# A change to a kernel

A Trainium2 kernel in raw Bass. Each change is traced through the code before it is run; then its result is given, and at the end why.

## The inputs

From the reference program:

~~~python
D_MODEL = 1024
BATCH = 1
SEQ = 256
DEPTH = 2
EXPAND = 2
MIX_W = EXPAND * D_MODEL
A_W = MIX_W // 2
B_W = MIX_W - A_W
POOL_WINDOWS = (2, 4, 8, 16)
POOL_GROUPS = len(POOL_WINDOWS)
POOL_CH = A_W // POOL_GROUPS
CONV_K = 31
IN0_W = A_W + 2 * B_W + MIX_W
HEAD_DIM = 64
N_HEADS = D_MODEL // HEAD_DIM
ATT_W = N_HEADS * HEAD_DIM
IN1_W = 4 * ATT_W
MOBA_BLOCK = 256
MOBA_TOPK = 3
Q_CHUNK = 32
N_EVEN = (DEPTH + 1) // 2
N_ODD = DEPTH // 2
EPS = 1e-6
kernel_name = "hybrid_pool_conformer_moba_block"
_drawn_inputs = setup_inputs
def setup_inputs(seed: int = 0) -> dict:
    key = jax.random.key(seed)
    ks = jax.random.split(key, 20)
    f32 = jnp.float32
    nrm = lambda k, shape, scale: jax.random.normal(k, shape, f32) * scale
    return {
        "x": nrm(ks[0], (BATCH, SEQ, D_MODEL), 1.0),
        "norm0_g": 1.0 + nrm(ks[1], (N_EVEN, D_MODEL), 0.05),
        "w_in0": nrm(ks[2], (N_EVEN, D_MODEL, IN0_W), D_MODEL ** -0.5),
        "pool_w": nrm(ks[3], (N_EVEN, POOL_GROUPS, POOL_CH, POOL_CH), POOL_CH ** -0.5),
        "pool_scale": 1.0 + nrm(ks[4], (N_EVEN, A_W), 0.1),
        "conv_w": nrm(ks[5], (N_EVEN, CONV_K, B_W), CONV_K ** -0.5),
        "conv_b": nrm(ks[6], (N_EVEN, B_W), 0.02),
        "cnorm_g": 1.0 + nrm(ks[7], (N_EVEN, B_W), 0.05),
        "cnorm_b": nrm(ks[8], (N_EVEN, B_W), 0.02),
        "w_out0": nrm(ks[9], (N_EVEN, MIX_W, D_MODEL), 0.5 * MIX_W ** -0.5),
        "norm1_g": 1.0 + nrm(ks[10], (N_ODD, D_MODEL), 0.05),
        "w_in1": nrm(ks[11], (N_ODD, D_MODEL, IN1_W), D_MODEL ** -0.5),
        "q_norm_g": 1.0 + nrm(ks[12], (N_ODD, HEAD_DIM), 0.05),
        "k_norm_g": 1.0 + nrm(ks[13], (N_ODD, HEAD_DIM), 0.05),
        "w_out1": nrm(ks[14], (N_ODD, ATT_W, D_MODEL), 0.5 * ATT_W ** -0.5),
    }
def setup_inputs(seed=0):
    import zlib
    import numpy as np
    out = dict(_drawn_inputs(seed))
    spreads = {}
    factors = {'norm0_g': 3.293,
     'pool_scale': 3.115,
     'conv_b': 8.0,
     'cnorm_g': 7.703,
     'cnorm_b': 8.0,
     'norm1_g': 6.1,
     'q_norm_g': 8.0,
     'k_norm_g': 8.0}
    for name, (base, spread) in spreads.items():
        noise = np.random.default_rng([zlib.crc32(name.encode()), seed]).standard_normal(out[name].shape)
        drawn = base * np.exp(spread * noise) if base else spread * noise
        out[name] = __import__('jax').numpy.asarray(drawn.astype(out[name].dtype))
    for name, factor in factors.items():
        out[name] = (out[name] * factor).astype(out[name].dtype)
    return out
~~~

## The kernel

This version passes the check below. Parts that the changes do not touch are left out, as marked.

~~~python
from contextlib import ExitStack
import concourse.bass as bass
from concourse import mybir
F32 = mybir.dt.float32
F32R = mybir.dt.float32r
ALU = mybir.AluOpType
ACT = mybir.ActivationFunctionType
AX_X = mybir.AxisListType.X
P = 128
S = 256
D = 1024
KD = D // P
TT = S // P
HEADS, DH = 16, 64
TAPS = 31
PAD = TAPS - 1
EPS = 1e-6
UNIT = 2048
UC = UNIT // KD
WINDOWS = (2, 4, 8, 16)
APAD = 16
FAR = 1.0e30
BG = [2 * i for i in range(4)]
BV = [2 * i + 1 for i in range(4)]
A = [8 + g for g in range(4)]
ZB = [12 + i for i in range(4)]
PW = 16
ZA = [17 + i for i in range(4)]
# ... lines 29 to 43 stand in the diff
NV = CW + KD * TAPS
IC = 0
DIST = IC + 4 * 15
IDN = DIST + 384
QSC = IDN + P
NC = QSC + KD
# ... lines 50 to 65 stand in the diff
BUILD = range(2, 8)
PER_BUILD = 6
LEAD = 6
PRODUCTS = 4
LAST_PRODUCT = ZA[0] - 1
def conv_order():
    first = [(g, k) for g in (0, 2) for k in range(1, TAPS)]
    second = [(g, k) for g in (1, 3) for k in range(1, TAPS)]
# ... lines 74 to 77 left out
def conv_plan():
    plan, last, used, count, rest = {}, {}, [], 0, conv_order()
    for n in range(BV[1], OA[0] + 1):
        plan[n] = []
        budget = LONG_SLOT if n in (A[2] + 1, ZB[0] + 1) else SLOT
        while rest and (budget > 0 or n == OA[0]):
            g, k = rest[0]
            tiles = CONV_GROUPS[g]
            pair = tiles[0] // 2
# ... lines 87 to 105 left out
EARLY = (BG[0], BV[0]), (Z1[0], Z1[1])
def hybrid_trunk(nc, xT, w, vec, const, out):
    with ExitStack() as ctx:
        def sb(name, shape, dt=F32):
            return ctx.enter_context(nc.sbuf_tensor(name, shape, dt))
        def sem(name):
            return ctx.enter_context(nc.semaphore(name))
# ... lines 113 to 126 stand in the diff
        u_lo = sb("u_lo", [P, PAD + S], F32R)
        root = sb("root", [P, S])
        rinv = sb("rinv", [P, S])
        V_ = sb("params", [P, NV])
        C_ = sb("consts", [P, NC])
        ones = sb("ones", [P, P])
        eps = sb("eps", [P, 1])
        primed = sb("primed", [P, 8])
        mhalf = sb("mhalf", [P, 8])
        qscale = sb("qscale", [P, KD])
        ident = C_[:, IDN:IDN + P]
        dist = C_[:, DIST:DIST + 384]
        scratch = sb("scratch", [P, 12800])
        at = 0
        def part(n):
            nonlocal at
            v = scratch[:, at:at + n]
            at += n
            return v
# ... lines 146 to 149 left out
        SG = part(2 * S)
        AP = part(2 * (APAD + S)).rearrange("p (c t) -> p c t", c=2)
        W1 = part(2 * (APAD + S)).rearrange("p (c t) -> p c t", c=2)
        W2 = part(2 * (APAD + S)).rearrange("p (c t) -> p c t", c=2)
        FX = part(2 * 15).rearrange("p (c t) -> p c t", c=2)
        assert at <= 12800
        PR = SZ[:, 0:KD, :]
# ... lines 157 to 166 stand in the diff
        pT = part(2 * 384).rearrange("p (b c) -> p b c", b=2)
        oz = part(2 * S).rearrange("p (b c) -> p b c", b=2)
        ss = part(2 * 8).rearrange("p (b c) -> p b c", b=2)
        sr = part(2 * 8).rearrange("p (b c) -> p b c", b=2)
        si = part(2 * 8).rearrange("p (b c) -> p b c", b=2)
        nmax = part(2 * 2).rearrange("p (b c) -> p b c", b=2)
        den = part(2 * 2).rearrange("p (b c) -> p b c", b=2)
        rden = part(2 * 2).rearrange("p (b c) -> p b c", b=2)
        assert at <= 12800
        bank = [ctx.enter_context(nc.psum_tensor(f"bank{i}", [P, 512], F32)) for i in range(8)]
        TR, SC, PV = bank[4], (bank[5], bank[6]), bank[7]
        x_in = [sem(f"x_in{i}") for i in range(2)]
        vec_in, const_in, stored = sem("vec_in"), sem("const_in"), sem("stored")
        raw_in = [sem(f"raw_in{i}") for i in range(RAW)]
        ones_set, pads_set, qs_set = sem("ones_set"), sem("pads_set"), sem("qs_set")
        hi_cut, lo_cut = sem("hi_cut"), sem("lo_cut")
        unit_done = sem("unit_done")
# ... lines 184 to 199 left out
        sz1_ready = sem("sz1_ready")
        qk_sq, qk_ss, qk_sr, qk_si, qk_normed = (
            sem("qk_sq"), sem("qk_ss"), sem("qk_sr"), sem("qk_si"), sem("qk_normed"))
        qk_turned, qk_out, v_out = sem("qk_turned"), sem("qk_out"), sem("v_out")
        scored, neg_ready, exped, rden_ready, prob_ready = (
            sem("scored"), sem("neg_ready"), sem("exped"), sem("rden_ready"), sem("prob_ready"))
        p_turned, p_out, pv_done, oz_ready, ozhi_ready, ozlo_ready = (
            sem("p_turned"), sem("p_out"), sem("pv_done"), sem("oz_ready"), sem("ozhi_ready"), sem("ozlo_ready"))
        block = ctx.enter_context(nc.Block())
        def diagonals(k):
            pair = (ya_hi, ya_lo) if k < CONV_CUT else (yb_hi, yb_lo)
            c, a = (k % CONV_CUT) // 2, P * (k % 2)
            return [t[:, c, a:a + P] for t in pair]
        def column(c, n=1):
            return V_[:, c:c + n]
        def halves(t, slot, half):
            return t[:, slot, half * (UNIT // 2):(half + 1) * (UNIT // 2)]
        @block.sync
        def _(sp):
            for i in range(2):
                sp.dma_start(X[:, 4 * i:4 * i + 4, :], xT[:, 4 * i:4 * i + 4, :]).then_inc(x_in[i], 16)
            for n in range(NU):
                m = n - RAW
                if m >= 0:
                    if m in NATIVE:
# ... lines 225 to 231 stand in the diff
                sp.wait_ge(x_updated, 4 + m + 1)
                sp.dma_start(out[:, 2 * m:2 * m + 2, :], X[:, 2 * m:2 * m + 2, :]).then_inc(stored, 16)
            sp.wait_ge(stored, 64)
        @block.gpsimd
        def _(pool):
            nc.gpsimd.memset(ones[:, :], 1.0 / D).then_inc(ones_set, 1)
# ... lines 238 to 246 left out
            for r in range(8):
                pool.wait_ge(qk_ss, r + 1)
                nc.gpsimd.tensor_scalar(sr[:, r % 2, :], ss[:, r % 2, :], EPS, None, ALU.add).then_inc(qk_sr, 1)
                pool.wait_ge(qk_sr, r + 1)
                nc.gpsimd.tensor_tensor(si[:, r % 2, :], sr[:, r % 2, :], mhalf[:, :], ALU.pow).then_inc(qk_si, 1)
        @block.scalar
        def _(act):
# ... lines 254 to 265 stand in the diff
                act.wait_ge(rms_sum, n)
                nc.scalar.activation(root[:, :], source[:, 0:S], ACT.Sqrt, bias=eps[:, 0:1]).then_inc(root_ready, 1)
            primings = 0
            def prime(func):
                nonlocal primings
                nc.scalar.activation(primed[:, primings:primings + 1], eps[:, :], func)
                primings += 1
            def high_h(step, m):
                act.wait_ge(h_ready, 4 * step + m + 1)
                to = h_hi if step % 2 else ya_hi
                nc.scalar.copy(to[:, 2 * m:2 * m + 2, :], H[:, 2 * m:2 * m + 2, :]).then_inc(hhi_ready, 1)
# ... lines 277 to 289 left out
            nc.scalar.copy(taps_hi[:, :], column(CW + TAPS * CONV_PE, TAPS)).then_inc(taps_cut, 1)
# ... lines 291 to 297 left out
            def build_diagonals(first, last):
                for k in range(first, min(last, TAPS)):
                    for part, t in zip(diagonals(k), (taps_hi, taps_lo)):
                        nc.scalar.mul(part, ident, t[:, k:k + 1].bitcast(F32)).then_inc(diag_ready, 1)
            for n in range(1, OA[0] + 1):
                if n + 2 != CUTS[2]:
                    cut_hi(n + 2)
                if n in BUILD:
                    if n == BUILD[0]:
                        act.wait_ge(taps_cut, 2)
                        act.wait_ge(const_in, 16)
                        act.wait_ge(unit_done, BV[0] + 1)
# ... lines 310 to 312 left out
                if n - 1 in ZA:
                    i = n - 1 - ZA[0]
                    if OA[i] not in NATIVE:
                        act.wait_ge(ya_ready, i + 1)
                        nc.scalar.copy(ya_hi[:, 2 * i:2 * i + 2, :], SZ[:, 2 * i:2 * i + 2, :]).then_inc(yahi_ready, 1)
                if n in ZB:
# ... lines 319 to 322 left out
                    nc.scalar.copy(yb_hi[:, 2 * g:2 * g + 2, :], YP[:, 2 * g:2 * g + 2, :]).then_inc(phi_ready, 1)
                for tiles, k, product, _, _ in CONV_PLAN.get(n, ()):
                    if product is None:
                        continue
                    if product >= PRODUCTS:
                        act.wait_ge(tap, PRODUCT_USED[product - PRODUCTS])
# ... lines 329 to 332 left out
                if n in BG:
                    i = n // 2
                    act.wait_ge(unit_done, n + 1)
                    if i >= 1:
                        act.wait_ge(u_ready, i)
                    nc.scalar.activation(SG[:, :], bank[n % 4][:, :], ACT.Sigmoid).then_inc(sig_ready, 1)
                if n in BG[1:] or n == A[0]:
                    for c in (n - 2, n - 1):
                        if c == n - 2:
                            act.wait_ge(u_ready, n // 2)
                        if c == CONV_PE:
                            nc.scalar.copy(u_hi[:, :], U[:, c, :]).then_inc(uhi_ready, 1)
                        else:
                            nc.scalar.activation(V[:, c, :], U[:, c, 0:S], ACT.Identity, bias=column(CB + c),
                                                 scale=column(CW + TAPS * c)).then_inc(first_tap, 1)
                if n in A:
                    g = n - A[0]
                    act.wait_ge(unit_done, n + 1)
# ... lines 351 to 354 left out
                    nc.scalar.copy(AP[:, :, APAD:APAD + S],
                                   bank[n % 4][:, :].rearrange("p (c t) -> p c t", c=2)).then_inc(a_ready, 1)
                if n in ZB or n in ZA:
                    i = n - ZB[0] if n in ZB else n - ZA[0]
                    c = (KD if n in ZB else 0) + 2 * i
                    act.wait_ge(unit_done, n + 1)
                    nc.scalar.activation(SZ[:, c:c + 2, :], bank[n % 4][:, :].rearrange("p (c t) -> p c t", c=2),
                                         ACT.Silu).then_inc(sz_ready, 1)
                if n == ZB[1]:
                    act.wait_ge(conv_done, 2)
                    nc.scalar.activation(V[:, CONV_PE, :], bank[5][:, 0:S], ACT.Identity,
                                         bias=column(CB + CONV_PE)).then_inc(conv_out, 1)
                if n == PW:
                    act.wait_ge(unit_done, n + 1)
                    act.wait_ge(plo_ready, 4)
                    for e in range(KD):
                        nc.scalar.mul(YP[:, e, :], bank[4 + e // 2][:, S * (e % 2):S * (e % 2) + S],
                                      column(PS + e)).then_inc(yp_ready, 1)
# ... lines 373 to 381 left out
            for m in range(5):
                for c in (2 * m, 2 * m + 1) if m < 4 else ():
                    act.wait_ge(normed, m + 1)
                    nc.scalar.activation(V[:, c, :], V[:, c, :], ACT.Silu, bias=column(CBETA + c),
                                         scale=column(CG + c)).then_inc(swished, 1)
                if m >= 1 and OB[m - 1] not in NATIVE:
                    act.wait_ge(yb_ready, m)
                    nc.scalar.copy(yb_hi[:, 2 * m - 2:2 * m, :], SZ[:, KD + 2 * m - 2:KD + 2 * m, :]).then_inc(ybhi_ready, 1)
# ... lines 390 to 402 left out
            def head_exp(h):
                for t, (a, b) in enumerate(((0, 128), (128, 384))):
                    act.wait_ge(neg_ready, 2 * h + t + 1)
                    if h >= 2 and t == 0:
                        act.wait_ge(p_turned, h - 1)
                    nc.scalar.activation(prob[:, h % 2, a:b], neg[:, h % 2, a:b], ACT.Exp, scale=-1.0,
                                         bias=nmax[:, h % 2, t:t + 1],
                                         accum_out=den[:, h % 2, t:t + 1]).then_inc(exped, 1)
            def head_turn_out(h):
                act.wait_ge(p_turned, h + 1)
                if h >= 2:
                    act.wait_ge(pv_done, h - 1)
                nc.scalar.copy(pT[:, h % 2, :], TR[:, 0:384]).then_inc(p_out, 1)
# ... lines 416 to 434 stand in the diff
                to = SZ1[:, 2 * i:2 * i + 2, :]
                if n in EARLY[1]:
                    late_gate(1, i, to, ACT.Silu, sz1_ready)
                else:
# ... lines 439 to 485 stand in the diff
                if n >= NU or n in NATIVE:
                    return
# ... lines 488 to 495 stand in the diff
                last.then_inc(h_ready, 1)
            def low_h(step, m):
                dve.wait_ge(hhi_ready, 4 * step + m + 1)
                hi, lo = (h_hi, h_lo) if step % 2 else (ya_hi, ya_lo)
                nc.vector.tensor_tensor(lo[:, 2 * m:2 * m + 2, :], H[:, 2 * m:2 * m + 2, :],
                                        hi[:, 2 * m:2 * m + 2, :].bitcast(F32), ALU.subtract).then_inc(hlo_ready, 1)
# ... lines 502 to 519 left out
            def over_rms(layer):
                if layer == 0:
                    dve.wait_ge(unit_done, BG[0] + 1)
# ... lines 523 to 529 left out
            def scale_late(layer, i, dst):
                n = EARLY[layer][i]
                dve.wait_ge(unit_done, n + 1)
                nc.vector.tensor_tensor(dst, bank[n % 4][:, :].rearrange("p (c t) -> p c t", c=2),
                                        rinv[:, :].unsqueeze(1).to_broadcast([P, 2, S]), ALU.mult).then_inc(late, 1)
# ... lines 535 to 545 left out
            nc.vector.tensor_tensor(taps_lo[:, :], column(CW + TAPS * CONV_PE, TAPS), taps_hi[:, :].bitcast(F32),
                                    ALU.subtract).then_inc(taps_cut, 1)
# ... lines 548 to 551 left out
            def window_sums(g):
                width = WINDOWS[g]
                dve.wait_ge(a_ready, g + 1)
                src = AP
                count = sum(lv + 2 for lv in range(g))
                for lv in range(g + 1):
# ... lines 558 to 562 left out
                    nc.vector.tensor_tensor(dst[:, :, lo:APAD + S], src[:, :, lo:APAD + S],
                                            src[:, :, lo - shift:APAD + S - shift], ALU.add).then_inc(win, 1)
                    src = dst
# ... lines 566 to 572 left out
                nc.vector.tensor_tensor(FX[:, :, 0:F], src[:, :, APAD:APAD + F], inv, ALU.mult).then_inc(win, 1)
                dve.wait_ge(win, count + g + 2)
                nc.vector.tensor_tensor(YP[:, 2 * g:2 * g + 2, 0:F], FX[:, :, 0:F], AP[:, :, APAD:APAD + F],
                                        ALU.subtract).then_inc(pooled, 1)
# ... lines 577 to 599 left out
            for n in range(1, OA[0] + 1):
# ... lines 601 to 634 left out
                if m in ZA and OA[i] not in NATIVE:
                    dve.wait_ge(yahi_ready, pairs_cut(OA, i + 1))
                    nc.vector.tensor_tensor(ya_lo[:, 2 * i:2 * i + 2, :], SZ[:, 2 * i:2 * i + 2, :],
                                            ya_hi[:, 2 * i:2 * i + 2, :].bitcast(F32), ALU.subtract).then_inc(yalo_ready, 1)
# ... lines 639 to 642 left out
            def normalise(m):
                nc.vector.tensor_tensor(V[:, 2 * m:2 * m + 2, :], V[:, 2 * m:2 * m + 2, :],
                                        rinv[:, :].unsqueeze(1).to_broadcast([P, 2, S]), ALU.mult).then_inc(normed, 1)
# ... lines 646 to 649 left out
            def low_yb(m):
                if OB[m] in NATIVE:
                    return
                dve.wait_ge(ybhi_ready, pairs_cut(OB, m + 1))
                nc.vector.tensor_tensor(yb_lo[:, 2 * m:2 * m + 2, :], SZ[:, KD + 2 * m:KD + 2 * m + 2, :],
                                        yb_hi[:, 2 * m:2 * m + 2, :].bitcast(F32), ALU.subtract).then_inc(yblo_ready, 1)
# ... lines 656 to 671 left out
            def residual(m, layer):
                if m < 3:
                    dve.wait_ge(bank_closed, 3 * layer + m + 1)
                else:
                    dve.wait_ge(unit_done, (Z1[0], NU)[layer])
# ... lines 677 to 693 left out
            def head_bias(h):
                slope = 2.0 ** (-8.0 * (h + 1) / HEADS)
                dve.wait_ge(scored, h + 1)
                if h >= 2:
                    dve.wait_ge(exped, 2 * h - 2)
                for t, (a, b) in enumerate(((0, 128), (128, 384))):
                    nc.vector.tensor_tensor_reduce(neg[:, h % 2, a:b], dist[:, a:b], SC[h % 2][:, a:b], slope, 3.0e38,
                                                   ALU.add, ALU.min,
                                                   nmax[:, h % 2, t:t + 1]).then_inc(neg_ready, 1)
            def head_scale(h):
                dve.wait_ge(exped, 2 * h + 2)
                nc.vector.reciprocal(rden[:, h % 2, :], den[:, h % 2, :]).then_inc(rden_ready, 1)
                dve.wait_ge(rden_ready, h + 1)
                for t, (a, b) in enumerate(((0, 128), (128, 384))):
                    nc.vector.tensor_scalar(prob[:, h % 2, a:b], prob[:, h % 2, a:b], rden[:, h % 2, t:t + 1], None,
                                            ALU.mult).then_inc(prob_ready, 1)
            def heads_gate(pair):
                dve.wait_ge(pv_done, 2 * pair + 2)
                if pair >= 2:
                    dve.wait_ge(ozlo_ready, pair - 1)
                    dve.wait_ge(ozhi_ready, pair - 1)
                if pair == 0:
                    dve.wait_ge(sz1_ready, 4)
                nc.vector.tensor_tensor(oz[:, pair % 2, :], PV[:, 0:S], SZ1[:, pair, :], ALU.mult).then_inc(oz_ready, 1)
            def heads_lo(pair):
# ... lines 719 to 774 stand in the diff
        def _(pe):
            def product(dst, stationary, moving, start, stop):
                (wh, wl), (ah, al) = stationary, moving
                nc.tensor.matmul(dst, wh, ah, start=start, stop=False, skip_group_check=True)
                nc.tensor.matmul(dst, wh, al, start=False, stop=False, skip_group_check=True)
                return nc.tensor.matmul(dst, wl, ah, start=False, stop=stop, skip_group_check=True)
            def arrived(n, half):
                if n in NATIVE:
                    if half == 0:
                        pe.wait_ge(raw_in[n % RAW], 16 * (n // RAW + 1))
# ... lines 785 to 791 stand in the diff
                    arrived(n, k // 4)
                if h_wait == 0 and n in NATIVE:
                    if k % 2 == 0:
                        pe.wait_ge(h_ready, k // 2 + 1)
                elif h_wait is not None and k % 2 == 0:
                    pe.wait_ge(hlo_ready, 4 * h_wait + k // 2 + 1)
                hi, lo = (ya_hi, ya_lo) if n in EARLY[0] + EARLY[1] else (h_hi, h_lo)
                for c in range(2):
                    a = k * UC + c * P
                    wr, wp = piece(n, a, a + P)
                    dst = bank[n % 4][:, c * S:c * S + S]
                    start, stop = k == 0 and c == 0, k == KD - 1
                    if n in NATIVE:
                        last = nc.tensor.matmul(dst, wr, H[:, k, :], start=start, stop=stop, skip_group_check=True)
                    else:
# ... lines 807 to 820 stand in the diff
                a = kt * D + m * P
                wr, wp = piece(n, a, a + P)
                y_hi, y_lo = y
                dst = bank[acc + m // 2][:, S * (m % 2):S * (m % 2) + S]
                if n in NATIVE:
                    return nc.tensor.matmul(dst, wr, SZ[:, (KD if n in OB else 0) + tile, :],
# ... lines 827 to 880 left out
            last.then_inc(unit_done, 1)
# ... lines 882 to 897 left out
            for i, n in enumerate(OA):
# ... lines 899 to 908 left out
                last.then_inc(unit_done, 1)
# ... lines 910 to 912 left out
            for i in range(2):
# ... lines 914 to 916 left out
                else:
                    pe.wait_ge(yblo_ready, pairs_cut(OB, i + 1))
# ... lines 919 to 922 left out
                last.then_inc(unit_done, 1)
            def closing(units, y, first_tile, acc, ready):
# ... lines 925 to 928 left out
                for m in range(KD):
                    for u, n in enumerate(units):
                        for kt in range(2):
                            last = out_product(n, kt, m, y, first_tile + 2 * u + kt, acc, False, u == len(units) - 1 and kt == 1)
                        if m == KD - 1 and u == 0 and len(units) == 2:
                            last.then_inc(unit_done, 1)
                    if m % 2 == 1 and m < KD - 1:
                        last.then_inc(bank_closed, 1)
                last.then_inc(unit_done, 1)
            closing(OB[2:], (yb_hi, yb_lo), 4, 4, (yblo_ready, pairs_cut(OB, 4)))
            for n in Z1:
                if n % 4 == 0:
                    pe.wait_ge(root_ready, 3)
                for k in range(KD):
                    channel_step(n, k, {Z1[0]: 2, Z1[2]: 3}.get(n))
                    if n == Z1[0] and k == 1:
# ... lines 945 to 972 stand in the diff
                turn_bank_free()
                for i, (a, b) in enumerate(((0, 0), (128, 128), (256, 256))):
                    last = nc.tensor.transpose(TR[:, a:a + P], prob[:, h % 2, b:b + P], ident)
# ... lines 976 to 1023 stand in the diff
                    pe.wait_ge(ozlo_ready, 2 * i + kt + 1)
# ... lines 1025 to 1040 stand in the diff
            for m in range(KD):
                out_product(O1[3], 0, m, (ya_hi, ya_lo), 6, 0, False, False)
            pe.wait_ge(ozlo_ready, 8)
            arrived(O1[3], 1)
            for m in range(KD):
                last = out_product(O1[3], 1, m, (ya_hi, ya_lo), 7, 0, False, True)
                if m % 2 == 1:
                    last.then_inc(bank_closed if m < KD - 1 else unit_done, 1)
def kernel(x, norm0_g, w_in0, pool_w, pool_scale, conv_w, conv_b, cnorm_g, cnorm_b, w_out0,
# ... lines 1050 to 1080 left out
    scale = -DH ** -0.5 * 2.0 ** (8.0 * (heads + 1) / HEADS)
# ... lines 1082 to 1094 left out
~~~

## The check

Each version is built for the chip and then run in the instruction-level simulator with its race detector on. The run must end, and the outputs must be finite and agree with the reference within bounds. A version can fail by a data race, a semaphore race, a deadlock, NaN or inf, wrong values, a read of memory that it has not written, or a refusal by the build. The simulator fills memory that was never written with NaN and refuses most reads of bytes that still belong to an earlier tile. The race detector takes semaphore waits and drains, with what follows from them, as order. Queue order serves between TensorE's matmuls and transposes, except in the row-tile case below; on another engine it does not order a compute instruction's write after an earlier compute instruction's read, whatever the distance. It also counts as data races, when nothing orders them, two engines on one PSUM bank and 32-partition quadrant, reads included; two matmuls from different row tiles of one tiling mode into one bank and quadrant; and two Pool instructions in which different Q7 cores both read or both write the same 16 partitions, the cores being counted from each operand's start partition. A wait on an engine's compute instruction covers its earlier compute instructions. Most reads of SBUF or PSUM bytes last written under another tensor's name are refused, padding included.

## Change 1, to the kernel above

~~~diff
--- before.py
+++ after.py
@@ -29,15 +29,16 @@
 OA = [21 + i for i in range(4)]
 OB = [25 + i for i in range(4)]
 Z1 = [29 + i for i in range(4)]
-KU = [33 + 3 * j for j in range(4)]
-QU = [34 + 3 * j for j in range(4)]
-VU = [35 + 3 * j for j in range(4)]
+KU = [33, 39]
+QU = [35, 41]
+VU = [37, 43]
+PAIRS = [33 + 2 * i for i in range(6)]
 O1 = [45 + i for i in range(4)]
 NU = 49
 NATIVE = frozenset((0, 5, 7, 9, 11, 13, 15, 17, 21, 22, 25))
 WARM = 20
 RAW = 4
-CUT = 3
+CUT = 4
 G0, PS, CB, CG, CBETA, G1 = (8 * i for i in range(6))
 GQ, GK = 48, 49
 CW = 50
@@ -50,16 +51,32 @@
 def cut_index(n):
     return sum(1 for m in range(n) if m not in NATIVE)
 CUTS = [n for n in range(NU) if n not in NATIVE]
+def stored_at(n):
+    if not PAIRS[0] <= n < O1[0]:
+        return n
+    pair, second = divmod(n - PAIRS[0], 2)
+    octet, kind = divmod(pair, 3)
+    return PAIRS[0] + 3 * (2 * octet + second) + kind
+def cut_slot(n):
+    return cut_index(n) % 3 if n < Z1[0] else (n - Z1[0]) % 4
+def released(n):
+    return n + 1 if n < PAIRS[0] or n >= O1[0] else PAIRS[(n - PAIRS[0]) // 2] + 2
+def slot_free(n):
+    if n == Z1[3]:
+        return released(OB[3])
+    before = [m for m in CUTS if m < n and cut_slot(m) == cut_slot(n)]
+    return released(before[-1]) if before else None
 def pairs_cut(units, i):
     return sum(1 for n in units[:i] if n not in NATIVE)
-STEPS = 24
-CUT_HI_AT, CUT_LO_AT = 2, 5
-SUM_AT, NORM_AT = 0, 4
-KT_AT, QT_AT = 15, STEPS + 1
-def head_steps(j):
-    gap, to_turn, to_values, first = (6, 7, 10, 4) if j < 3 else (4, 6, 9, 3)
-    scores = [gap * i + first for i in range(4)]
+STEPS = 48
+CUT_HI_AT, CUT_LO_AT = (3, 9), (5, 11)
+SUM_AT, NORM_AT = (0, 1), (5, 8)
+KT_AT, QT_AT = (24, 28), (STEPS - 6, STEPS - 3)
+def head_steps(octet):
+    gap, to_turn, to_values, first = (4, 7, 10, 3) if octet == 0 else (3, 6, 9, 11)
+    scores = [gap * i + first + octet * VAL_STEP for i in range(8)]
     return scores, [s + to_turn for s in scores], [s + to_values for s in scores]
+VAL_STEP = 32
 CONV_GROUPS = ((0, 1), (2, 3), (4, 5), (6,))
 CONV_PE = 7
 CONV_CUT = 16
@@ -113,14 +130,13 @@
         raw = sb("raw", [P, RAW, UNIT])
         w_hi = sb("w_hi", [P, CUT, UNIT], F32R)
         w_lo = sb("w_lo", [P, CUT, UNIT], F32R)
+        yb_hi, yb_lo = [w[:, CUT - 1, :].rearrange("p (c t) -> p c t", c=KD) for w in (w_hi, w_lo)]
         X = sb("X", [P, KD, S])
         H = sb("H", [P, KD, S])
         h_hi = sb("h_hi", [P, KD, S], F32R)
         h_lo = sb("h_lo", [P, KD, S], F32R)
         ya_hi = sb("ya_hi", [P, KD, S], F32R)
         ya_lo = sb("ya_lo", [P, KD, S], F32R)
-        yb_hi = sb("yb_hi", [P, KD, S], F32R)
-        yb_lo = sb("yb_lo", [P, KD, S], F32R)
         taps_hi = sb("taps_hi", [P, TAPS], F32R)
         taps_lo = sb("taps_lo", [P, TAPS], F32R)
         u_hi = sb("u_hi", [P, PAD + S], F32R)
@@ -157,10 +173,10 @@
         SQ = YP
         at = 0
         SZ1 = part(KD * S).rearrange("p (c t) -> p c t", c=KD)
-        qT = part(4 * S).rearrange("p (b c t) -> p b c t", b=2, c=2)
-        kT = part(4 * S).rearrange("p (b c t) -> p b c t", b=2, c=2)
-        vv = part(4 * S).rearrange("p (b t c) -> p b t c", b=2, t=2)
-        qn = part(4 * S).rearrange("p (b t c) -> p b t c", b=2, t=2)
+        qT = part(8 * S).rearrange("p (b c t) -> p b c t", b=2, c=4)
+        kT = part(8 * S).rearrange("p (b c t) -> p b c t", b=2, c=4)
+        vv = part(8 * S).rearrange("p (b t c) -> p b t c", b=2, t=2)
+        qn = part(4 * S).rearrange("p (t c) -> p t c", t=2)
         sq1 = part(2 * S)
         neg = part(2 * 384).rearrange("p (b c) -> p b c", b=2)
         prob = part(2 * 384).rearrange("p (b c) -> p b c", b=2)
@@ -225,7 +241,7 @@
                         sp.wait_ge(unit_done, m + 1)
                     else:
                         sp.wait_ge(lo_cut, 2 * cut_index(m) + 2)
-                sp.dma_start(raw[:, n % RAW, :], w[n, :, :]).then_inc(raw_in[n % RAW], 16)
+                sp.dma_start(raw[:, n % RAW, :], w[stored_at(n), :, :]).then_inc(raw_in[n % RAW], 16)
                 if n == 3:
                     sp.dma_start(C_[:, :], const).then_inc(const_in, 16)
             for m in range(4):
@@ -254,12 +270,11 @@
             def cut_hi(n):
                 if n >= NU or n in NATIVE:
                     return
-                s = cut_index(n)
                 act.wait_ge(raw_in[n % RAW], 16 * (n // RAW + 1))
-                if s >= CUT:
-                    act.wait_ge(unit_done, CUTS[s - CUT] + 1)
+                if slot_free(n):
+                    act.wait_ge(unit_done, slot_free(n))
                 for half in range(2):
-                    nc.scalar.copy(halves(w_hi, s % CUT, half), halves(raw, n % RAW, half)).then_inc(hi_cut, 1)
+                    nc.scalar.copy(halves(w_hi, cut_slot(n), half), halves(raw, n % RAW, half)).then_inc(hi_cut, 1)
             def square(group, m, source):
                 nc.scalar.activation(SQ[:, 2 * m:2 * m + 2, :], source[:, 2 * m:2 * m + 2, :], ACT.Square).then_inc(sq_ready, 1)
             def take_root(source, n):
@@ -416,19 +431,17 @@
             def heads_hi(pair):
                 act.wait_ge(oz_ready, pair + 1)
                 nc.scalar.copy(ya_hi[:, pair, :], oz[:, pair % 2, :]).then_inc(ozhi_ready, 1)
-            def attention_step(j, s):
-                for quad, at in ((j - 1, s + STEPS), (j, s)):
-                    if not 0 <= quad < 4:
-                        continue
-                    scores, turns, values = head_steps(quad)
-                    for i in range(4):
-                        if at == scores[i] + 1:
-                            head_exp(4 * quad + i)
-                        if at == turns[i]:
-                            head_turn_out(4 * quad + i)
-                    for i in (1, 3):
-                        if at == values[i] + 2:
-                            heads_hi(2 * quad + i // 2)
+            def attention_step(s):
+                for octet in range(2):
+                    scores, turns, values = head_steps(octet)
+                    for i in range(8):
+                        if s == scores[i] + 1:
+                            head_exp(8 * octet + i)
+                        if s == turns[i]:
+                            head_turn_out(8 * octet + i)
+                    for i in (1, 3, 5, 7):
+                        if s == values[i] + 2:
+                            heads_hi(4 * octet + i // 2)
             for i, n in enumerate(Z1):
                 if i > 1:
                     cut_hi(n + 2)
@@ -439,47 +452,49 @@
                     act.wait_ge(unit_done, n + 1)
                     nc.scalar.activation(to, bank[n % 4][:, :].rearrange("p (c t) -> p c t", c=2),
                                          ACT.Silu).then_inc(sz1_ready, 1)
-            def qk_squares(n, j, isq):
-                r = 2 * j + isq
-                act.wait_ge(unit_done, n + 1)
-                if r >= 1:
-                    act.wait_ge(qk_ss, r)
-                nc.scalar.activation(sq1[:, :], bank[n % 4][:, :], ACT.Square, scale=DH ** -0.5).then_inc(qk_sq, 1)
-            def qk_turn_out(j, isq):
-                r = 2 * j + isq
-                act.wait_ge(qk_turned, r + 1)
+            def qk_squares(n, octet, isq):
+                for t in range(TT):
+                    r = 4 * octet + 2 * isq + t
+                    act.wait_ge(unit_done, n + t + 1)
+                    if r >= 1:
+                        act.wait_ge(qk_ss, r)
+                    nc.scalar.activation(sq1[:, :], bank[(n + t) % 4][:, :], ACT.Square,
+                                         scale=DH ** -0.5).then_inc(qk_sq, 1)
+            def qk_turn_out(octet, isq, half):
+                act.wait_ge(qk_turned, 4 * octet + 2 * isq + half + 1)
                 if isq:
                     act.wait_ge(qs_set, 1)
-                for c in range(2):
-                    nc.scalar.mul((qT if isq else kT)[:, j % 2, c, :], TR[:, c * S:c * S + S],
-                                  qscale[:, 2 * j + c:2 * j + c + 1] if isq else column(GK)).then_inc(qk_out, 1)
-            for j in range(4):
-                for u, n in enumerate((KU[j], QU[j], VU[j])):
-                    for step in range(8):
-                        s = 8 * u + step
-                        if j and s == QT_AT - STEPS:
-                            qk_turn_out(j - 1, 1)
-                        attention_step(j - 1, s)
-                        if step == CUT_HI_AT:
-                            cut_hi(n + 2)
-                        if s == KT_AT:
-                            qk_turn_out(j, 0)
+                for c in (2 * half, 2 * half + 1):
+                    a = 4 * octet + c
+                    nc.scalar.mul((qT if isq else kT)[:, octet, c, :], TR[:, (c % 2) * S:(c % 2) * S + S],
+                                  qscale[:, a:a + 1] if isq else column(GK)).then_inc(qk_out, 1)
+            def value_out(octet):
+                n = VU[octet]
+                for t in range(TT):
+                    act.wait_ge(unit_done, n + t + 1)
+                    nc.scalar.copy(vv[:, octet, t, :], bank[(n + t) % 4][:, :]).then_inc(v_out, 1)
+            for octet in range(2):
+                for u, n in enumerate((KU[octet], QU[octet], VU[octet])):
+                    for i in range(16):
+                        s = 16 * u + i
+                        for half in range(2):
+                            if s == KT_AT[half]:
+                                qk_turn_out(octet, 0, half)
+                            if s == QT_AT[half]:
+                                qk_turn_out(octet, 1, half)
+                        attention_step(s + STEPS * (octet - 1))
+                        if i in CUT_HI_AT:
+                            cut_hi(n + 2 + CUT_HI_AT.index(i))
                     if u < 2:
-                        qk_squares(n, j, u)
+                        qk_squares(n, octet, u)
                     else:
-                        act.wait_ge(unit_done, n + 1)
-                        if j >= 2:
-                            act.wait_ge(pv_done, 4 * (j - 1))
-                        nc.scalar.copy(vv[:, j % 2, :, :], bank[n % 4][:, :].rearrange("p (t c) -> p t c", t=2)
-                                       ).then_inc(v_out, 1)
-            for s in range(STEPS + 12):
-                if s == QT_AT - STEPS:
-                    qk_turn_out(3, 1)
-                attention_step(3 + s // STEPS, s % STEPS)
-                if s == 2:
-                    cut_hi(O1[0] + 2)
-                if s == 10:
-                    cut_hi(O1[0] + 3)
+                        value_out(octet)
+            for s in range(STEPS, STEPS + 40):
+                attention_step(s)
+                if s == STEPS + 2:
+                    cut_hi(O1[2])
+                if s == STEPS + 6:
+                    cut_hi(O1[3])
         @block.vector
         def _(dve):
             def cut_lo(n, parts=(0, 1)):
@@ -488,8 +503,8 @@
                 s = cut_index(n)
                 for half in parts:
                     dve.wait_ge(hi_cut, 2 * s + half + 1)
-                    nc.vector.tensor_tensor(halves(w_lo, s % CUT, half), halves(raw, n % RAW, half),
-                                            halves(w_hi, s % CUT, half).bitcast(F32), ALU.subtract).then_inc(lo_cut, 1)
+                    nc.vector.tensor_tensor(halves(w_lo, cut_slot(n), half), halves(raw, n % RAW, half),
+                                            halves(w_hi, cut_slot(n), half).bitcast(F32), ALU.subtract).then_inc(lo_cut, 1)
             def gained(layer, m):
                 for c in (2 * m, 2 * m + 1):
                     last = nc.vector.tensor_scalar(H[:, c, :], X[:, c, :], column((G0, G1)[layer] + c), None, ALU.mult)
@@ -719,56 +734,54 @@
                 dve.wait_ge(ozhi_ready, pair + 1)
                 nc.vector.tensor_tensor(ya_lo[:, pair, :], oz[:, pair % 2, :], ya_hi[:, pair, :].bitcast(F32),
                                         ALU.subtract).then_inc(ozlo_ready, 1)
-            def attention_step(j, s):
-                for quad, at in ((j - 1, s + STEPS), (j, s)):
-                    if not 0 <= quad < 4:
-                        continue
-                    scores, turns, values = head_steps(quad)
-                    for i in range(4):
-                        if at == scores[i]:
-                            head_bias(4 * quad + i)
-                        if at == scores[i] + 3:
-                            head_scale(4 * quad + i)
-                    for i in (1, 3):
-                        if at == values[i] + 1:
-                            heads_gate(2 * quad + i // 2)
-                        if at == values[i] + 3:
-                            heads_lo(2 * quad + i // 2)
+            def attention_step(s):
+                for octet in range(2):
+                    scores, turns, values = head_steps(octet)
+                    for i in range(8):
+                        if s == scores[i]:
+                            head_bias(8 * octet + i)
+                        if s == scores[i] + 3:
+                            head_scale(8 * octet + i)
+                    for i in (1, 3, 5, 7):
+                        if s == values[i] + 1:
+                            heads_gate(4 * octet + i // 2)
+                        if s == values[i] + 3:
+                            heads_lo(4 * octet + i // 2)
             for i, n in enumerate(Z1):
                 if i > 1:
                     cut_lo(n + 2)
                 if n in EARLY[1]:
                     scale_late(1, i, SZ1[:, 2 * i:2 * i + 2, :])
-            def qk_sums(j, isq):
-                r = 2 * j + isq
+            def qk_sums(r):
                 dve.wait_ge(qk_sq, r + 1)
-                nc.vector.tensor_reduce(ss[:, isq, :], sq1[:, :].rearrange("p (h d) -> p h d", d=DH),
+                nc.vector.tensor_reduce(ss[:, r % 2, :], sq1[:, :].rearrange("p (h d) -> p h d", d=DH),
                                         AX_X, ALU.add).then_inc(qk_ss, 1)
-            def qk_norm(n, j, isq):
-                r = 2 * j + isq
-                src = bank[n % 4][:, :].rearrange("p (h d) -> p h d", d=DH)
+            def qk_norm(n, r):
+                t = r % 2
+                src = bank[(n + t) % 4][:, :].rearrange("p (h d) -> p h d", d=DH)
                 dve.wait_ge(qk_si, r + 1)
-                if r >= 2:
-                    dve.wait_ge(qk_turned, r - 1)
-                nc.vector.tensor_tensor(qn[:, isq, :, :].rearrange("p t (h d) -> p (t h) d", d=DH), src,
-                                        si[:, isq, :].unsqueeze(2).to_broadcast([P, 8, DH]),
+                if r >= 2 and t == 0:
+                    dve.wait_ge(qk_turned, r)
+                nc.vector.tensor_tensor(qn[:, t, :].rearrange("p (h d) -> p h d", d=DH), src,
+                                        si[:, t, :].unsqueeze(2).to_broadcast([P, 8, DH]),
                                         ALU.mult).then_inc(qk_normed, 1)
-            for j in range(4):
-                for u, n in enumerate((KU[j], QU[j], VU[j])):
-                    for step in range(8):
-                        attention_step(j - 1, 8 * u + step)
-                        if step == SUM_AT and u > 0:
-                            qk_sums(j, u - 1)
-                        if step == NORM_AT and u > 0:
-                            qk_norm(n - 1, j, u - 1)
-                        if step == CUT_LO_AT:
-                            cut_lo(n + 2)
-            for s in range(STEPS + 12):
-                attention_step(3 + s // STEPS, s % STEPS)
-                if s == 2:
-                    cut_lo(O1[0] + 2)
-                if s == 10:
-                    cut_lo(O1[0] + 3)
+            for octet in range(2):
+                for u, n in enumerate((KU[octet], QU[octet], VU[octet])):
+                    for i in range(16):
+                        attention_step(16 * u + i + STEPS * (octet - 1))
+                        for half in range(2):
+                            if u and i == SUM_AT[half]:
+                                qk_sums(4 * octet + 2 * (u - 1) + half)
+                            if u and i == NORM_AT[half]:
+                                qk_norm(n - 2, 4 * octet + 2 * (u - 1) + half)
+                            if i == CUT_LO_AT[half]:
+                                cut_lo(n + 2 + half)
+            for s in range(STEPS, STEPS + 40):
+                attention_step(s)
+                if s == STEPS + 2:
+                    cut_lo(O1[2])
+                if s == STEPS + 6:
+                    cut_lo(O1[3])
             for m in range(4):
                 residual(m, 1)
         @block.tensor
@@ -785,7 +798,7 @@
                 else:
                     pe.wait_ge(lo_cut, 2 * cut_index(n) + half + 1)
             def piece(n, a, b):
-                s = cut_index(n) % CUT
+                s = cut_slot(n)
                 return raw[:, n % RAW, a:b], (w_hi[:, s, a:b], w_lo[:, s, a:b])
             def channel_step(n, k, h_wait=None):
                 if k % 4 == 0:
@@ -807,14 +820,15 @@
                         last = product(dst, wp, (hi[:, k, :], lo[:, k, :]), start, stop)
                 if k == KD - 1:
                     last.then_inc(unit_done, 1)
-            def token_step(n, k):
-                if k % 4 == 0:
+            def token_step(n, k, t):
+                if k % 4 == 0 and t == 0:
                     arrived(n, k // 4)
-                _, (wh, wl) = piece(n, k * UC, (k + 1) * UC)
-                for t in range(TT):
-                    ah, al = h_hi[:, k, t * P:t * P + P], h_lo[:, k, t * P:t * P + P]
-                    last = product(bank[n % 4][:, t * UC:t * UC + UC], (ah, al), (wh, wl),
-                                   k == 0 and t == 0, k == KD - 1)
+                    arrived(n + 1, k // 4)
+                s = cut_slot(n)
+                wh, wl = [w[:, s:s + 2, k * UC:(k + 1) * UC] for w in (w_hi, w_lo)]
+                ah, al = h_hi[:, k, t * P:t * P + P], h_lo[:, k, t * P:t * P + P]
+                last = product(bank[(n + t) % 4][:, :].rearrange("p (b c) -> p b c", b=2), (ah, al), (wh, wl),
+                               k == 0, k == KD - 1)
                 if k == KD - 1:
                     last.then_inc(unit_done, 1)
             def out_product(n, kt, m, y, tile, acc, start, stop):
@@ -945,28 +959,29 @@
                         square_sums(8, (0, 1), bank[0], False)
                     if n == Z1[0] and k == 2:
                         square_sums(0, (6, 7), bank[0], True)
-            def turn_qk(j, isq):
-                pe.wait_ge(qk_normed, 2 * j + isq + 1)
+            def turn_qk(octet, isq, half):
+                r = 4 * octet + 2 * isq
+                pe.wait_ge(qk_normed, r + 2)
                 turn_bank_free()
                 for c in range(2):
                     for t in range(TT):
-                        last = nc.tensor.transpose(TR[:, c * S + t * P:c * S + t * P + P],
-                                                   qn[:, isq, t, c * P:c * P + P], ident)
+                        a = (2 * half + c) * P
+                        last = nc.tensor.transpose(TR[:, c * S + t * P:c * S + t * P + P], qn[:, t, a:a + P], ident)
                 last.then_inc(qk_turned, 1)
-                turned.append(("qk", 4 * j + 2 * isq + 2))
+                turned.append(("qk", 2 * (r + half + 1)))
             turned = []
             def turn_bank_free():
                 if turned:
                     kind, count = turned[-1]
                     pe.wait_ge(qk_out if kind == "qk" else p_out, count)
             def head_scores(h):
-                j, c, r = h // 4, (h // 2) % 2, DH * (h % 2)
-                pe.wait_ge(qk_out, 4 * j + 4)
+                j, c, r = h // 8, (h // 2) % 4, DH * (h % 2)
+                pe.wait_ge(qk_out, 8 * j + 6 + 2 * (c // 2))
                 if h >= 2:
                     pe.wait_ge(neg_ready, 2 * h - 2)
-                nc.tensor.matmul(SC[h % 2][:, 0:P], qT[r:r + DH, j % 2, c, 0:P], kT[r:r + DH, j % 2, c, 0:P],
+                nc.tensor.matmul(SC[h % 2][:, 0:P], qT[r:r + DH, j, c, 0:P], kT[r:r + DH, j, c, 0:P],
                                  start=True, stop=True, skip_group_check=True)
-                nc.tensor.matmul(SC[h % 2][:, P:P + S], qT[r:r + DH, j % 2, c, P:S], kT[r:r + DH, j % 2, c, :],
+                nc.tensor.matmul(SC[h % 2][:, P:P + S], qT[r:r + DH, j, c, P:S], kT[r:r + DH, j, c, :],
                                  start=False, stop=True, skip_group_check=True).then_inc(scored, 1)
             def head_turn(h):
                 pe.wait_ge(prob_ready, 2 * h + 2)
@@ -976,48 +991,50 @@
                 last.then_inc(p_turned, 1)
                 turned.append(("p", h + 1))
             def head_values(h):
-                j, r = h // 4, DH * (h % 2)
+                j, r = h // 8, DH * (h % 2)
                 pe.wait_ge(p_out, h + 1)
-                pe.wait_ge(v_out, j + 1)
+                pe.wait_ge(v_out, 2 * j + 2)
                 if h % 2 == 0 and h >= 2:
                     pe.wait_ge(oz_ready, h // 2)
-                a = DH * (h % 4)
-                nc.tensor.matmul(PV[r:r + DH, 0:S], vv[:, j % 2, 0, a:a + DH], pT[:, h % 2, 0:S],
+                a = DH * (h % 8)
+                nc.tensor.matmul(PV[r:r + DH, 0:S], vv[:, j, 0, a:a + DH], pT[:, h % 2, 0:S],
                                  start=True, stop=False, skip_group_check=True)
-                nc.tensor.matmul(PV[r:r + DH, P:S], vv[:, j % 2, 1, a:a + DH], pT[:, h % 2, S:S + P],
+                nc.tensor.matmul(PV[r:r + DH, P:S], vv[:, j, 1, a:a + DH], pT[:, h % 2, S:S + P],
                                  start=False, stop=True, skip_group_check=True).then_inc(pv_done, 1)
-            def attention_step(j, s):
-                for quad, at in ((j - 1, s + STEPS), (j, s)):
-                    if not 0 <= quad < 4:
-                        continue
-                    scores, turns, values = head_steps(quad)
-                    for i in range(4):
-                        if at == scores[i]:
-                            head_scores(4 * quad + i)
-                        if at == turns[i]:
-                            head_turn(4 * quad + i)
-                        if at == values[i]:
-                            head_values(4 * quad + i)
+            def attention_step(s):
+                for octet in range(2):
+                    scores, turns, values = head_steps(octet)
+                    for i in range(8):
+                        if s == scores[i]:
+                            head_scores(8 * octet + i)
+                        if s == turns[i]:
+                            head_turn(8 * octet + i)
+                        if s == values[i]:
+                            head_values(8 * octet + i)
+            def pair_banks_free(n, t):
+                m = n - 4
+                if m in Z1:
+                    pe.wait_ge(sz1_ready, m + t - Z1[0] + 1)
+                elif m in VU:
+                    pe.wait_ge(v_out, 2 * VU.index(m) + t + 1)
+                else:
+                    pe.wait_ge(qk_normed, 4 * ((m - KU[0]) // 6) + (m - KU[0]) % 6 + t + 1)
             pe.wait_ge(const_in, 16)
-            for j in range(4):
-                for u, n in enumerate((KU[j], QU[j], VU[j])):
-                    m = n - 4
-                    if m in Z1:
-                        pe.wait_ge(sz1_ready, m - Z1[0] + 1)
-                    elif m in VU:
-                        pe.wait_ge(v_out, VU.index(m) + 1)
-                    else:
-                        pe.wait_ge(qk_normed, 2 * ((m - KU[0]) // 3) + (m - KU[0]) % 3 + 1)
-                    for k in range(KD):
-                        s = 8 * u + k
-                        if s == KT_AT:
-                            turn_qk(j, 0)
-                        if j and s == QT_AT - STEPS:
-                            turn_qk(j - 1, 1)
-                        attention_step(j - 1, s)
-                        token_step(n, k)
+            for octet in range(2):
+                for u, n in enumerate((KU[octet], QU[octet], VU[octet])):
+                    for i in range(16):
+                        s = 16 * u + i
+                        for half in range(2):
+                            if s == KT_AT[half]:
+                                turn_qk(octet, 0, half)
+                            if s == QT_AT[half]:
+                                turn_qk(octet, 1, half)
+                        attention_step(s + STEPS * (octet - 1))
+                        if i < 2:
+                            pair_banks_free(n, i)
+                        token_step(n, i // 2, i % 2)
             pe.wait_ge(qk_normed, 8)
-            s = 0
+            s = STEPS
             for i in range(3):
                 n = O1[i]
                 for kt in range(2):
@@ -1025,16 +1042,14 @@
                     arrived(n, kt)
                     for m in [2, 3, 4, 5, 6, 7, 0, 1]:
                         if m % 2 == 0:
-                            if s == QT_AT - STEPS:
-                                turn_qk(3, 1)
-                            attention_step(3, s)
+                            attention_step(s)
                             s += 1
-                        if i == 0 and kt == 0 and m == 0:
-                            pe.wait_ge(v_out, 4)
+                        if i == 0 and kt == 0 and m in (6, 0):
+                            pe.wait_ge(v_out, 3 if m == 6 else 4)
                         last = out_product(n, kt, m, (ya_hi, ya_lo), 2 * i + kt, 0, i == 0 and kt == 0, False)
                 last.then_inc(unit_done, 1)
-            while s < STEPS + 12:
-                attention_step(4, s % STEPS)
+            while s < STEPS + 40:
+                attention_step(s)
                 s += 1
             pe.wait_ge(ozlo_ready, 7)
             arrived(O1[3], 0)
~~~

### Trace

1. Hunks in order.
   - Unit tables: KU/QU/VU become paired units, PAIRS is added, CUT goes 3 to 4.
   - `stored_at`, `cut_slot`, `released`, `slot_free` and new step tables appear; `head_steps` covers eight heads.
   - `yb_hi`/`yb_lo` become views of slot 3 of `w_hi`/`w_lo`.
   - Scratch: qT, kT and vv double, qn loses its buffer index.
   - SP loads `w[stored_at(n)]`.
   - ACT: cut_hi waits, attention_step, qk_squares, qk_turn_out, value_out.
   - DVE: cut_lo slots, attention_step, qk_sums, qk_norm.
   - PE: `piece`, a 512-wide token_step, turn_qk, head_scores, head_values, pair_banks_free, O1 waits on v_out.

2. Space. Two 2048-float slots are added and two 2048-float tensors removed: net zero. Layer-1 scratch is 4·2048 (SZ1, qT, kT, vv) + 1024 + 512 + 3·768 + 512 + 48 + 12 = 12604 floats, under the asserted 12800.

3. Is any unit's data misplaced? n=33 stays 33; n=34 gives pair 0, second 1, so 36; n=35 gives 34; n=40 gives 42; n=44 gives 44. Unit pair (33,34) therefore holds the K of old quads 0 and 1, and (39,40) quads 2 and 3. Bank column 256·second + c is then head 64·i of the octet, which agrees with `a = DH * (h % 8)`.

4. Cut slots. Before 29 the index is modulo 3, so slot 3 is untouched while yb lives there. Non-native 26, 27, 28 have cut_index 15, 16, 17, slots 0, 1, 2. Unit 29 (slot 0) waits unit_done 27, 30 waits 28, 31 waits 29, all as before. Unit 32 takes slot 3 and waits `released(OB[3])` = 29. The closing of OB[2:] is the printed last reader of yb, and its final matmul raises unit_done to 29. The old wait for 32 was CUTS[18]+1 = 30, so the new one comes earlier and adds no cycle. DVE's w_lo write follows through hi_cut.

5. Paired slots. 33, 34, 35, 36 use 0, 1, 2, 3 and wait 30, 31, 32, 33. Both 37 and 38 wait released = 35. That matters because `w[:, s:s + 2, ...]` reads both slots in both t passes; count 35 comes from t=1 at k=7, after every read. 39 and 40 wait 37; 45 and 46 wait 43; 47 and 48 wait 45. Each s in token_step is 0 or 2, so the slice stays in bounds. Cuts are complete: Z1 makes 33 and 34, each pair n makes n+2 and n+3 up to 46, and the tail makes 47 and 48. DVE uses the same order.

6. Is the token matmul legal? Moving is 128 × (2·256) = 512 columns, stationary 128 columns, output one whole 2 KiB bank. `start` at k==0 is set only on the product's first matmul in each bank. The Trainium skill's PSUM page has such a first matmul clear the bank's bits and the rest accumulate; t=0 and t=1 use different banks, so neither clears the other.

7. Bank reuse. n=33 waits sz1_ready 1, 2; n=35 waits 3, 4; n=37 (banks 1, 2) waits qk_normed 1, 2; n=39 waits 3, 4; n=41 waits v_out 1, 2; n=43 waits qk_normed 5, 6. Each wait precedes the first write of that bank, i=0 or i=1. ACT's square read precedes the norm by sq, ss, sr, si. In O1, banks 1 and 2 held units 41 and 42, covered by qk_normed 8; bank 3 held 43, waited at m=6 with v_out 3; bank 0 held 44, waited at m=0 with v_out 4.

8. The norm chain. r runs 0..7, matching Pool's range(8). sq1: ACT waits qk_ss r. Could ss or si be overwritten early? sums(2) follows norm(1) on DVE, which waited qk_si 2, so Pool has finished r=0 and 1; Pool's r=2 write of si follows qk_ss 3, after norm(0). Single qn: norm(2) waits qk_turned 2, norm(4) waits 4, norm(6) waits 6; t=1 follows. Each count includes both halves' transposes.

9. Blocking between ACT and DVE: after t=0, ACT stops for qk_ss r before the second square. DVE reaches sums at i=0 of the next pair; in octet 1 `attention_step(16)` precedes it, with no head at 16 (scores 3, 7, …, 31; scale 6, 10, …; gates 18, 26, 34, 42; lows 20, 28, 36, 44).

10. The tightest wait is PE at s=24: turn_qk waits for the norm that DVE issues at s=24 after attention_step(24). A head_bias there would wait on PE for ever. Octet 0 scores are 23 and 27, scale 22 and 26, so DVE has none at 24. ACT's turn-out at 24 follows PE. At s=42, Q norms were at 37 and 40. This suspicion dies on the arithmetic.

11. Transpose bank counts: qk_out rises 2 per half; turned entries are 2, 4, 6, 8, then 10, 12, 14, 16. ACT waits qk_turned 1..8 in that order. head_scores(0) needs 6 (K both halves and Q half 0), head 4 needs 8, head 8 needs 14, head 12 needs 16. Head 8 scores at 43, after Q half 0 at 42; head 12 at 55.

12. Head schedule. Octet 0: exp(h) needs turn(h−2) at score−1. Octet 1: scores 43..64, turns 49..70, values 52..73; exp at score+1 needs turn(h−2), at score(h). Values(h−1) and turn(h) share a step, but the loop puts i=h−1 first and its p_out came three steps earlier. pT overwrite waits pv_done h−1, values(h−2) at score+3, before turn at +6. Even head_values waits oz_ready: h=10 at 58, gate at 56.

13. Tail. O1 starts at s=48, four steps per kt. Unit (2,0) begins after step 63 and needs ozlo 5, produced at 58; (2,1) begins after 67 and needs 6, produced at 64. ozlo 7 and 8 come at 70 and 76, within 88. head_values(8) at 52 needs v_out 4, which ACT issues after step 47.

14. Row tiles: SC[h%2] keeps one row half per bank; PV matmuls contract 128 rows. vv, qT and kT are indexed by octet and written once, so the removed pv_done wait has no reuse to guard. Overlaid layer-0 scratch is older than the unit_done, qk_normed and qk_turned waits before those writes, though its left-out lines cannot be read.

15. Weighing. No fault was found. The riskiest new access is the cut of unit 32 into slot 3 over yb; `return released(OB[3])` closes it. What remains is the left-out code that might use yb or CUT otherwise. The forecast is that it passes.

Verdict before the run: it passes the check (chance of passing: 87 in 100).

### Result

The version passed the check.

## Why change 1 passed

A near version deadlocked:

~~~text
DeadlockException: Deadlock detected!
simulate(): machine quiescent with 21 timeline(s) still parked — deadlock:
  Core 0: PE waits for ACT, ACT waits for PE.
  Core 0: PE is stuck at I-3699 (Matmult, kernel.py:990): qk_out (Sem161) is 8 and must be >= 10. ACT I-754 (Activation, kernel
~~~

From that version to this one:

~~~diff
--- before.py
+++ after.py
@@ -72,5 +72,5 @@
 CUT_HI_AT, CUT_LO_AT = (3, 9), (5, 11)
 SUM_AT, NORM_AT = (0, 1), (5, 8)
-KT_AT, QT_AT = (26, 32), (STEPS - 6, STEPS - 3)
+KT_AT, QT_AT = (24, 28), (STEPS - 6, STEPS - 3)
 def head_steps(octet):
     gap, to_turn, to_values, first = (4, 7, 10, 3) if octet == 0 else (3, 6, 9, 11)
@@ -478,12 +478,12 @@
                     for i in range(16):
                         s = 16 * u + i
-                        attention_step(s + STEPS * (octet - 1))
                         for half in range(2):
-                            if i == CUT_HI_AT[half]:
-                                cut_hi(n + 2 + half)
                             if s == KT_AT[half]:
                                 qk_turn_out(octet, 0, half)
                             if s == QT_AT[half]:
                                 qk_turn_out(octet, 1, half)
+                        attention_step(s + STEPS * (octet - 1))
+                        if i in CUT_HI_AT:
+                            cut_hi(n + 2 + CUT_HI_AT.index(i))
                     if u < 2:
                         qk_squares(n, octet, u)
~~~

The place most easily broken is the shared transpose bank `TR`. PE runs `turn_qk` before `attention_step`, and every later transpose goes through `turn_bank_free`, which waits for ACT to copy out the previous one. ACT must therefore drain in the same order. The rule comes from the code's waits and from each engine's in-order stream.

In the near version `KT_AT` was `(26, 32)`. In octet 1, PE at step 26 issued `turn_qk(1, 0, 0)`, recording `2 * (r + half + 1)` = 10. It then reached `head_turn(4)`, whose turn step is 19 + 7 = 26, and waited for `qk_out` 10. That is the message's "qk_out (Sem161) is 8 and must be >= 10" on a Matmult. ACT ran `attention_step` first, so `head_turn_out(4)`, which waits for `p_turned` 5, stood ahead of the `qk_turn_out` that would raise `qk_out`. The printed message breaks off before ACT's wait.

This version places `qk_turn_out` before `attention_step` on ACT, as on PE, and `KT_AT` = `(24, 28)` avoids the turn steps 10, 14, ..., 38. Either edit alone removes this cycle by the arithmetic (not run).

On a chip. No chip run of this version is shown, and a pass in the simulator leaves that open.

The trace in hindsight. The forecast was right. Steps 10 and 11 decided it, but only in part. Step 10 tested step 24 against DVE's work and said that "ACT's turn-out at 24 follows PE". Step 11 listed the `qk_out` counts. Neither compared ACT's order of `qk_turn_out` and `attention_step` with PE's, nor the K turns at 24 and 28 with head turns at 22, 26 and 30, which is where the near version hung. The slot, bank, placement and tail numbers of steps 3 to 5, 7, 12 and 13 recount correctly. Steps 4 and 14 leaned partly on left-out lines: other users of `yb_hi`/`yb_lo` and the overlaid layer-0 scratch. The pass settles those doubts for the simulator only.

To carry over. When a step table moves work that shares one PSUM bank between PE and ACT, list both engines' fills and drains of that bank within each step, and check that ACT drains in PE's order.
